# A change to a kernel

A Trainium2 kernel in raw Bass. Each change is traced through the code before it is run; then its result is given, and at the end why.

## The inputs

From the reference program:

~~~python
D_MODEL = 2048
BATCH = 1
SEQ = 512
DEPTH = 1
DEC_BATCH = 8
DEC_SEQ = 1
PAST_LEN = 2048
PAGE_SIZE = 128
HEAD_DIM = 128
N_HEADS = D_MODEL // HEAD_DIM
N_KV_HEADS = 4
KV_GROUP = N_HEADS // N_KV_HEADS
ATT_WIDTH = N_HEADS * HEAD_DIM
KV_WIDTH = N_KV_HEADS * HEAD_DIM
IDX_HEADS = 16
IDX_DIM = 128
IDX_SCALE = (IDX_HEADS * IDX_DIM) ** -0.5
TOPK_MAX = 256
Q_BLOCK = 128
POOL_WINDOWS = (2, 4, 8, 16)
POOL_GROUPS = 4
POOL_WIDTH = D_MODEL // 2
POOL_GROUP_DIM = POOL_WIDTH // POOL_GROUPS
POOL_STATE = max(POOL_WINDOWS) - 1
ROPE_THETA = 10000.0
EPS = 1e-6
IN_SIZES = (ATT_WIDTH, KV_WIDTH, KV_WIDTH, IDX_HEADS * IDX_DIM, IDX_DIM, IDX_HEADS,
            ATT_WIDTH, POOL_WIDTH, POOL_WIDTH, D_MODEL, D_MODEL)
IN_WIDTH = sum(IN_SIZES)
kernel_name = 'dsa_pool_gated_hybrid_step'
_drawn_inputs = setup_inputs
def setup_inputs(seed: int = 0) -> dict:
    key = jax.random.key(seed)
    ks = jax.random.split(key, 20)
    f = jnp.float32
    n_pages = PAST_LEN // PAGE_SIZE
    n_used = DEC_BATCH * n_pages
    n_pool = n_used + max(n_used // 4, 1)
    def nrm(k, shape, s):
        return jax.random.normal(k, shape, f) * s
    page_table = jax.random.permutation(ks[8], n_pool)[:n_used].reshape(DEC_BATCH, n_pages).astype(jnp.int32)
    return {
        'x_prompt': nrm(ks[0], (BATCH, SEQ, D_MODEL), 1.0),
        'x_sample': nrm(ks[1], (DEC_BATCH, DEC_SEQ, D_MODEL), 1.0),
        'c_prompt': nrm(ks[2], (BATCH, D_MODEL), 1.0),
        'c_sample': nrm(ks[3], (DEC_BATCH, D_MODEL), 1.0),
        'cache_k': nrm(ks[4], (DEPTH, n_pool, PAGE_SIZE, N_KV_HEADS, HEAD_DIM), 1.0),
        'cache_v': nrm(ks[5], (DEPTH, n_pool, PAGE_SIZE, N_KV_HEADS, HEAD_DIM), 1.0),
        'cache_kidx': nrm(ks[6], (DEPTH, n_pool, PAGE_SIZE, IDX_DIM), 1.0),
        'state_pool': nrm(ks[7], (DEPTH, DEC_BATCH, POOL_STATE, POOL_WIDTH), 1.0),
        'page_table': page_table,
        'g_norm': 1.0 + nrm(ks[9], (DEPTH, D_MODEL), 0.01),
        'w_ada': nrm(ks[10], (DEPTH, D_MODEL, 3 * D_MODEL), 0.5 * D_MODEL ** -0.5),
        'b_ada': nrm(ks[11], (DEPTH, 3 * D_MODEL), 0.01),
        'w_in': nrm(ks[12], (DEPTH, D_MODEL, IN_WIDTH), D_MODEL ** -0.5),
        'w_pool': nrm(ks[13], (DEPTH, POOL_GROUPS, POOL_GROUP_DIM, POOL_GROUP_DIM), POOL_GROUP_DIM ** -0.5),
        's_pool': 1.0 + nrm(ks[14], (DEPTH, POOL_WIDTH), 0.1),
        'w_a_proj': nrm(ks[15], (DEPTH, ATT_WIDTH, D_MODEL), ATT_WIDTH ** -0.5),
        'w_b_proj': nrm(ks[16], (DEPTH, POOL_WIDTH, D_MODEL), POOL_WIDTH ** -0.5),
        'w_out': nrm(ks[17], (DEPTH, D_MODEL, D_MODEL), D_MODEL ** -0.5),
        'g_final': 1.0 + nrm(ks[18], (D_MODEL,), 0.01),
    }
def setup_inputs(seed=0):
    import zlib
    import numpy as np
    out = dict(_drawn_inputs(seed))
    spreads = {}
    factors = {'g_norm': 5.916, 'b_ada': 4.969, 'g_final': 5.658}
    for name, (base, spread) in spreads.items():
        noise = np.random.default_rng([zlib.crc32(name.encode()), seed]).standard_normal(out[name].shape)
        drawn = base * np.exp(spread * noise) if base else spread * noise
        out[name] = __import__('jax').numpy.asarray(drawn.astype(out[name].dtype))
    for name, factor in factors.items():
        out[name] = (out[name] * factor).astype(out[name].dtype)
    return out
~~~

## The kernel

This version passes the check below. Parts that the changes do not touch are left out, as marked.

~~~python
from contextlib import ExitStack
import numpy as np
import concourse.bass as bass
import concourse.mybir as mybir
F32 = mybir.dt.float32
F32R = mybir.dt.float32r
BF16 = mybir.dt.bfloat16
U32 = mybir.dt.uint32
I32 = mybir.dt.int32
ALU = mybir.AluOpType
ACT = mybir.ActivationFunctionType
AX = mybir.AxisListType
P = 128
D = 2048
KT = D // P
SEQ = 512
NB = 8
TOK = SEQ + NB
HALF = TOK // 2
# ... lines 20 to 40 left out
RING_USE = [RING_AT[:u].count(RING_AT[u]) for u in range(ADA_UNITS)]
RING_LAST = [max(u for u in range(ADA_UNITS) if RING_AT[u] == i) for i in range(RING)]
STAGES = 8
STAGE_ADA = [RING_AT.count(i) for i in range(STAGES)]
Q_A, Q_B, Q_C, Q_D, Q_E, Q_F1, Q_F2, Q_G, Q_END = 0, 9, 13, 29, 37, 53, 61, 69, 77
# ... lines 46 to 49 left out
class Chain:
    def __init__(self, eng, sem):
        self.eng, self.sem, self.base, self.k, self.per = eng, sem, 0, 0, None
    def count(self, ins):
        ins.then_inc(self.sem, 1)
        self.k += 1
    def step(self, ins):
        self.count(ins)
        self.eng.wait_ge(self.sem, self.at + self.k)
    at = 0
    def enter(self, i, first, per):
        self.base += self.k
        self.at = self.base + (i - first) * per
# ... lines 63 to 66 left out
        self.at, self.k = self.base, 0
ROW_GROUPS = (slice(0, 5, 4), slice(1, 2, 1), slice(2, 3, 1), slice(3, 4, 1))
def build(nc, t, out):
# ... lines 70 to 76 left out
    def at(name, off, shape, dt=F32):
        size = int(np.prod(shape[1:])) * (2 if dt == BF16 else 4)
        assert off + size <= 229368 - BASE, (name, off, size)
        return nc.alloc_sbuf_tensor_at(name, shape, dt, offset=BASE + off)
    act_hi = at("act_hi", 0, [P, KT, TOK], F32R)
    act_lo = at("act_lo", 33280, [P, KT, TOK], F32R)
    square_dump = at("square_dump", 33280, [P, D])
    raw = [at(f"raw{p}", 66560 + 8192 * p, [P, 2048]) for p in range(2)]
    whi = [at(f"whi{p}", 82944 + 8192 * p, [P, 2048], F32R) for p in range(2)]
    wlo = [at(f"wlo{p}", 99328 + 8192 * p, [P, 2048], F32R) for p in range(2)]
    A0 = 115712
    ident = at("ident", A0, [P, P])
    identb = at("identb", A0 + 512, [P, P], BF16)
    misc = at("misc", A0 + 768, [P, 512])
    qSm = at("qSm", A0 + 2816, [P, 528])
    sgaS = at("sgaS", A0 + 5376, [P, HEADS, NB])
    attS = at("attS", A0 + 5888, [P, HEADS, NB])
    A1 = A0 + 6400
# ... lines 95 to 101 left out
    H = at("H", A2 + 40960, [P, KT, TOK])
    modb = [at(f"modb{c}", A2 + 74240 + 2048 * c, [P, 512]) for c in range(2)]
    cWide = at("cWide", A2, [P, KT, 32])
    mA = at("mA", TAIL, [P, KT, 9])
    mB = at("mB", TAIL + 576, [P, KT, 9])
# ... lines 107 to 112 left out
    cosT = at("cosT", A3 + 8192, [P, TOK])
    sinT = at("sinT", A3 + 10272, [P, TOK])
    kiT = at("kiT", A3 + 12352, [P, TOK])
    accS = at("accS", A3 + 14432, [P, 1280])
    reluP = at("reluP", A3 + 19552, [P, 1280])
    qiT = [at(f"qiT{p}", A3 + 24672 + 2080 * p, [P, TOK]) for p in range(2)]
    swp = at("swp", A3 + 28832, [P, TOK])
    ebuf = at("ebuf", A3 + 30912, [P, TOK])
    wiT = at("wiT", A3 + 32992, [HEADS, TOK])
    kT = at("kT", A2, [P, KVH, TOK])
# ... lines 123 to 125 left out
    silu_ga = at("silu_ga", BG, [P, HEADS, TOK])
    ktok = at("ktok", A3 + 52224, [P, 4, 512])
    stok = at("stok", A3 + 60416, [NB, 2, 512])
    vT = [at(f"vT{p}", A3 + 64512 + 2080 * p, [P, TOK]) for p in range(2)]
# ... lines 130 to 143 left out
    pool_hi = at("pool_hi", A2, [P, 8, TOK], F32R)
    pool_lo = at("pool_lo", A2 + 16640, [P, 8, TOK], F32R)
    big1 = at("big1", A2, [P, KT, TOK])
    big2 = at("big2", A2 + 33280, [P, KT, TOK])
# ... lines 148 to 150 left out
    ub = [at(f"ub{p}", Z0 + 12288 + 2112 * p, [P, 16 + SEQ]) for p in range(2)]
    ext = [at(f"ext{p}", Z0 + 16512 + 512 * p, [P, NB, 16]) for p in range(2)]
    win = [at(f"win{p}", Z0 + 17536 + 2112 * p, [P, 16 + SEQ]) for p in range(2)]
    pooled = at("pooled", Z0 + 21760, [P, 2, TOK])
# ... lines 155 to 157 left out
    Z = A2 + 66560
    e_back = at("e_back", Z, [P, TOK])
    s_back = at("s_back", Z + 2080, [P, TOK])
# ... lines 161 to 163 left out
    ptf = at("ptf", TAIL + 2816, [NB, PAGES])
    pti = at("pti", TAIL + 2880, [NB, PAGES], I32)
    ksel = at("ksel", Z + 5216, [P, 2, 512])
    vsel = at("vsel", Z + 9312, [P, 2, 512])
    rowf = at("rowf", A1, [NB, 6, 256])
    kselT = at("kselT", A1, [P, KVH, 256])
    pS = at("pS", A1 + 4096, [P, 256])
    pST = at("pST", A1 + 5120, [P, 64])
    oS = at("oS", A1 + 5376, [P, P])
    att_stage = [at(f"att_stage{s}", Z + 5216 + 2048 * s if s < 4 else A1 + 2048 * (s - 4), [P, SEQ])
                 for s in range(STAGES)]
    gate_wide = at("gate_wide", Z, [P, KT, 32])
    gate_part = at("gate_part", Z + 2048, [P, 512])
# ... lines 177 to 190 stand in the diff
    ss = misc[:, 72:80]
    rstd = misc[:, 80:88]
    mxq = misc[:, 88:92]
    nmq = misc[:, 92:96]
    sumq = misc[:, 96:100]
    rq = misc[:, 100:104]
    wiq = misc[:, 104:152]
# ... lines 198 to 204 stand in the diff
    eps = misc[:, 400:401]
    lane = misc[:, 403:404]
    sum4 = misc[:, 404:413]
    qiS_rows = qiS[:].rearrange("p (r x) -> p r x", x=144)[:, :, 0:P].rearrange("p r (j c) -> p r j c", c=32)
    vS = misc[:, 480:512].rearrange("p (k b) -> p k b", b=NB)
    acc = [ctx.enter_context(nc.psum_tensor(f"acc{p}", [P, 2, 512], F32)) for p in range(2)]
    ps = ctx.enter_context(nc.psum_tensor("ps", [P, 4, 512], F32))
    accv = [a[:, :, 0:HALF] for a in acc]
    modT = [acc[g % 2][:, 1, 128:200].rearrange("p (m t b) -> p m t b", m=2, b=9) for g in range(4)]
    xsT = acc[0][:, 1, 0:128].rearrange("p (t b) -> p t b", b=NB)
    att_dram = nc.dram_tensor("att_dram", (HEADS, P, SEQ), F32).ap()
    gate_dram = nc.dram_tensor("gate_dram", (NB + 1, D), F32).ap()
    raw_landed = [sem(f"raw_landed{p}") for p in range(2)]
# ... lines 218 to 220 left out
    unit_done = [sem(f"unit_done{p}") for p in range(2)]
    acc_free = [sem(f"acc_free{p}") for p in range(2)]
    S = sem
# ... lines 224 to 226 left out
    def quarter(w, kq, c):
        return w[kq * 512:(kq + 1) * 512, bass.ds(c, 512)].rearrange("(k p) n -> p k n", p=P)
# ... lines 229 to 232 left out
    def _(sp):
        def load(q, p, src, first=False):
            if not first:
                sp.wait_ge(lo_ready[p], q)
            k, n = src.shape[1], src.shape[2]
            dst = raw[p][:, 0:k * n].rearrange("p (k n) -> p k n", n=n)
            sp.dma_start(dst, src).then_inc(raw_landed[p], 16)
        def load_ada(u):
            if RING_USE[u]:
                former = max(v for v in range(u) if RING_AT[v] == RING_AT[u])
                sp.wait_ge(S("ring_done"), former + 1)
            sp.dma_start(ring[RING_AT[u]][:].rearrange("p (k n) -> p k n", n=512),
                         quarter(w_ada, u % 4, 512 * ADA_CHUNKS[u // 4])).then_inc(stage_landed[RING_AT[u]], 16)
        for n, (dst, src) in enumerate((
                         (rows_cs[:], t["c_sample"].rearrange("b (t p) -> (b t) p", p=P)),
                         (rows_cp[:], t["c_prompt"].rearrange("b (t p) -> (b t) p", p=P)),
                         (ident[:], t["k_ident"]),
# ... lines 250 to 256 stand in the diff
            if n == 2:
                load_ada(0)
        sp.dma_start(pgi[:], t["page_table"].rearrange("(o b) n -> o b n", o=1).broadcast_to([P, NB, PAGES])
                     ).then_inc(S("pages_landed"), 16)
        for u in range(ADA_UNITS):
            if u >= 1:
                load_ada(u)
            if u == ADA_UNITS - 4:
                sp.wait_ge(S("ring_done"), RING_LAST[0] + 1)
                load(Q_A, 0, cols(w_in, C_WI), first=True)
            if u == 1:
                sp.dma_start(xs[:], t["x_sample"].rearrange("b s d -> (b s) d")).then_inc(S("xs_landed"), 16)
            if 2 <= u < 6:
# ... lines 270 to 272 left out
        load(Q_A, 1, cols(w_in, C_KI), first=True)
# ... lines 274 to 276 left out
        with sp.Fori(0, 8) as i:
# ... lines 278 to 292 left out
        with sp.Fori(1, HEADS) as h:
# ... lines 294 to 318 left out
        with sp.Fori(Q_E + 1, Q_F1) as q:
# ... lines 320 to 323 left out
        with sp.Fori(1, 8) as i:
# ... lines 325 to 329 left out
        for k in range(KT):
# ... lines 331 to 343 left out
        for n in range(2, 2 * 8):
            load(Q_F2 + n // 2, n % 2, cols(w_a, P * n))
            if n == 4:
                sp.wait_ge(S("att_split"), KT)
                load_gate_bias(0)
            c, part = divmod(n - 4, 3)
            if n >= 4 and part < 2:
                load_gate_unit(4 * c + 2 * part)
                load_gate_unit(4 * c + 2 * part + 1)
            if n >= 7 and part == 0:
                sp.wait_ge(S("gate_row_ready"), c)
                sp.dma_start(gate_dram[:, 512 * (c - 1):512 * c], gate_row[:]).then_inc(S("gate_stored"), 16)
                load_gate_bias(c)
        for kq in range(2):
            load(Q_G, kq, quarter(w_out, kq, 0))
        sp.wait_ge(S("gate_used"), 16)
        sp.dma_start(ys[:], t["x_sample"].rearrange("b s d -> (b s) d")).then_inc(S("g_landed"), 16)
# ... lines 361 to 366 stand in the diff
        sp.dma_start(gate_p[:], gate_dram[0:1, :].broadcast_to([P, D])).then_inc(S("g_landed"), 16)
        sp.dma_start(gate_s[:], gate_dram[1:NB + 1, :]).then_inc(S("g_landed"), 16)
        sp.dma_start(gfin[:], t["g_final"].rearrange("(o d) -> o d", o=1).broadcast_to([P, D])
                     ).then_inc(S("g_landed"), 16)
        sp.dma_start(xch[:], t["x_prompt"][0, :, 0:512].rearrange("(t p) n -> p t n", p=P)
# ... lines 372 to 377 stand in the diff
                         ).then_inc(S("xch_landed"), 16)
        for n, i in enumerate((0, 4, 1, 2, 3)):
            sp.wait_ge(S("y_ready"), n + 1)
            sp.wait_ge(S("y_scaled"), n + 1)
            dst, src = (out["y_p"][i * P:(i + 1) * P, :], yrow[:, i, :]) if i < 4 else (out["y_s"], ys[:])
            sp.dma_start(dst, src).then_inc(S("out_y"), 16)
        sp.wait_ge(S("out_y"), 5 * 16)
    @block.gpsimd
    def _(pool):
        def low_part(p, a, b):
            return nc.gpsimd.tensor_tensor(wlo[p][:, a:b], raw[p][:, a:b], whi[p][:, a:b].bitcast(F32), ALU.subtract)
        def lo(q, p, n=2048):
            pool.wait_ge(hi_ready[p], q + 1)
# ... lines 391 to 395 left out
        with pool.Fori(Q_A + 1, Q_B + 1) as q:
# ... lines 397 to 406 left out
        pool.wait_ge(S("act_lo_ready"), KT)
# ... lines 408 to 422 left out
        with pool.Fori(1, HEADS) as h:
# ... lines 424 to 428 left out
        with pool.Fori(Q_D + 1, Q_E) as q:
            lo(q, 0)
            lo(q, 1)
        with pool.Fori(Q_E, Q_F1) as q:
# ... lines 433 to 457 left out
        with pool.Fori(Q_F2 + 1, Q_G) as q:
            lo(q, 0)
            lo(q, 1)
        with pool.Fori(Q_G, Q_END) as q:
            lo(q, 0)
            lo(q, 1)
    @block.scalar
    def _(act):
        def hi(q, p, first=False, n=2048):
            act.wait_ge(raw_landed[p], 16 * (q + 1))
            if not first:
                act.wait_ge(unit_done[p], q)
            nc.scalar.copy(whi[p][:, 0:n], raw[p][:, 0:n]).then_inc(hi_ready[p], 1)
        def root(n, c, summed, count):
# ... lines 472 to 478 stand in the diff
            act.wait_ge(S(f"x_landed{i}") if i < 4 else S("xs_landed"), 16)
            done = 0 if i == 4 else i + 1
            if done:
                act.wait_ge(S("ss_ready"), done)
            nc.scalar.activation(square_dump[0:n, :], x, ACT.Square, accum_out=ss[0:n, i:i + 1]
                                 ).then_inc(S("ss_ready"), 1)
            if i == 4:
                act.wait_ge(S("eps_ready"), 1)
            root(n, slice(i, i + 1), S("ss_ready"), done + 1)
        def x_columns(i):
            act.wait_ge(S("xT_done"), i + 1)
            for j in range(2):
                last = nc.scalar.copy(H[:, 4 * j:4 * j + 4, i * P:(i + 1) * P],
                                      ps[:, j, :].rearrange("p (k n) -> p k n", n=P))
            last.then_inc(S("xT_act"), 1)
        def mod_rows(c):
# ... lines 495 to 497 left out
            nc.scalar.copy(modb[c % 2][:], acc[c % 2][:, 0, :]).then_inc(S("mod_rows"), 1)
        def act_high(g):
            for k in range(4 * g, 4 * g + 4):
                act.wait_ge(S("H_ready"), k + 1)
                nc.scalar.copy(act_hi[:, k, :], H[:, k, :]).then_inc(S("act_hi_ready"), 1)
# ... lines 503 to 521 left out
        hi(Q_A, 0, first=True)
# ... lines 523 to 525 left out
        hi(Q_A, 1, first=True)
        act_high(3)
        def relu_scores(h, first=False):
# ... lines 529 to 539 left out
        relu_scores(0, first=True)
        with act.Fori(1, 8) as i:
# ... lines 542 to 545 left out
        def chunk_keys(u):
# ... lines 547 to 549 left out
            nc.scalar.copy(kiTc[u % 4][:].rearrange("p (c r) -> p r c", r=4),
# ... lines 551 to 570 left out
        def body_c(h, first=False):
            q = Q_C + h
            hi(q + 1, 0)
            if not first:
                act.wait_ge(S("attn_T"), h)
                nc.scalar.copy(probT[:, 0:512], ps[:, 0, :]).then_inc(S("pt_act"), 1)
            hi(q + 1, 1)
            act.wait_ge(unit_done[1], q + 1)
# ... lines 579 to 588 left out
            if not first:
                act.wait_ge(S("attn_evac"), h)
                act.dma_start(att_dram[bass.ds(h - 1, 1)].rearrange("o p n -> (o p) n"), silu_ga[:, h - 1, 0:SEQ]
                              ).then_inc(S("att_stored"), 16)
        body_c(0, first=True)
        with act.Fori(1, HEADS) as h:
            body_c(h)
        act.wait_ge(S("attn_T"), HEADS)
        nc.scalar.copy(probT[:, 0:512], ps[:, 0, :]).then_inc(S("pt_act"), 1)
        act.wait_ge(S("attn_evac"), HEADS)
        act.dma_start(att_dram[HEADS - 1], silu_ga[:, HEADS - 1, 0:SEQ]).then_inc(S("att_stored"), 16)
        for g in range(4):
# ... lines 601 to 606 left out
            for j in range(2):
                act.wait_ge(unit_done[j], q + 2)
# ... lines 609 to 613 left out
                nc.scalar.copy(pool_hi[:, 2 * g + j, :], s_back[:]).then_inc(S("pool_hi_ready"), 1)
        act.wait_ge(S("pg_ready"), 8)
        def merge_b(j, first=False, n=1024):
# ... lines 617 to 622 left out
        merge_b(0, first=True)
        with act.Fori(1, KT - 1) as j:
            merge_b(j)
        merge_b(KT - 1, n=2048)
        act.wait_ge(S("smb_ready"), KT)
        def att_high(k):
            act.wait_ge(stage_landed[k % STAGES], 16 * (STAGE_ADA[k % STAGES] + k // STAGES + 1))
            nc.scalar.copy(act_hi[:, k, 0:SEQ], att_stage[k % STAGES][:])
            nc.scalar.copy(act_hi[:, k, SEQ:TOK], attS[:, k, :]).then_inc(S("att_hi_ready"), 1)
# ... lines 632 to 634 left out
        for n in range(2 * (Q_F2 - Q_F1) + 1):
# ... lines 636 to 642 left out
            if n == 2 * (Q_F2 - Q_F1):
                act.wait_ge(unit_done[1], Q_F2)
# ... lines 645 to 653 left out
            if 0 <= n - 5 < NB:
                act.wait_ge(S("sa_T"), n - 4)
                nc.scalar.copy(kselT[:, 0:2, :].rearrange("p a n -> p (a n)"), ps[:, 0, :]).then_inc(S("sa_ka"), 1)
                if n - 4 < NB:
                    new_rows(ksel, out["k_s"], n - 4, S("ksel_new"))
                if n > 5:
                    act.wait_ge(S("sa_pv"), n - 5)
                new_rows(vsel, out["v_s"], n - 5, S("vsel_new"))
        for k in range(8, KT):
            att_high(k)
        with act.Fori(Q_F2, Q_G - 1) as q:
            hi(q + 1, 0)
            hi(q + 1, 1)
        hi(Q_G, 0)
        act.wait_ge(unit_done[1], Q_G)
        for k in range(KT):
            act.wait_ge(S("m_ready"), k + 1)
# ... lines 671 to 685 stand in the diff
                else:
                    act.wait_ge(S("ys_added"), c + 1)
                    src, parts = ys[:, bass.ds(512 * c, 512)], NB
                if not (first and n == 0):
                    act.wait_ge(S("ssy_ready"), 5 * c + n)
                nc.scalar.activation(sq_dump[0:parts, :], src, ACT.Square,
                                     accum_out=ssq[0:parts, i, bass.ds(c, 1)]).then_inc(S("ssy_ready"), 1)
                if final and i:
                    norm_group(n - 1)
        def norm_group(g):
            rows = ROW_GROUPS[g]
            root(P, rows, S("ssy_sum"), g + 1)
            act.wait_ge(S("rstd_ready"), g + 1)
# ... lines 699 to 701 left out
        act.wait_ge(S("sm_zero"), 2)
        out_squares(0, first=True)
        with act.Fori(1, 3) as c:
# ... lines 705 to 707 left out
    def _(dve):
        v = nc.vector
        chain = Chain(dve, sem("dve_chain"))
        step = chain.step
        def inverse_root(n, c, count):
            var, root, tmp = ss[0:n, c], rstd[0:n, c], newton[0:n, c]
            dve.wait_ge(S("root_ready"), count)
            step(v.tensor_scalar(var, var, 1.0 / D, EPS, ALU.mult, ALU.add))
            step(v.reciprocal(root, root))
            step(v.tensor_tensor(tmp, root, root, ALU.mult))
            step(v.tensor_tensor(tmp, tmp, var, ALU.mult))
            step(v.tensor_scalar(tmp, tmp, -0.5, 1.5, ALU.mult, ALU.add))
            return v.tensor_tensor(root, root, tmp, ALU.mult)
# ... lines 721 to 727 stand in the diff
        step(last)
        pg = pgf[:].rearrange("p n b -> p (n b)")
        step(v.scalar_tensor_tensor(pg, pg, 32.0, lane.broadcast_to([P, 4 * NB]), ALU.mult, ALU.add))
        v.tensor_copy(pgr[:], pg).then_inc(S("pgr_ready"), 1)
        dve.wait_ge(S("rows_T"), 1)
        v.tensor_copy(cT[:, :, 1:9], ps[:, 0, 0:128].rearrange("p (b t) -> p t b", b=NB))
        v.tensor_copy(bT, ps[:, 1, 16:64])
        v.tensor_copy(misc[:, 48:72], ps[:, 1, 64:88])
        step(v.tensor_copy(cT[:, :, 0], ps[:, 1, 0:16]))
        v.tensor_copy(cWide[:, :, 0:NB + 1], cT).then_inc(S("cT_ready"), 1)
        step(inverse_root(NB, slice(4, 5), 1))
        v.tensor_scalar(xs[:], xs[:], rstd[0:NB, 4:5], None, ALU.mult).then_inc(S("xs_ready"), 1)
        def x_hat(i):
            step(inverse_root(P, slice(i, i + 1), i + 2))
# ... lines 742 to 751 left out
        v.tensor_copy(H[:, :, SEQ:TOK], xsT).then_inc(S("xs_ready"), 1)
# ... lines 753 to 759 left out
        def act_low(k):
            dve.wait_ge(S("act_hi_ready"), k + 1)
            v.tensor_tensor(act_lo[:, k, :], H[:, k, :], act_hi[:, k, :].bitcast(F32), ALU.subtract
                            ).then_inc(S("act_lo_ready"), 1)
        def modulate(g):
            def per_tok(a):
                return a[:, 4 * g:4 * g + 4].unsqueeze(2).broadcast_to([P, 4, 9])
            ks = slice(4 * g, 4 * g + 4)
# ... lines 768 to 771 left out
            step(v.tensor_tensor(H[:, ks, SEQ:TOK], H[:, ks, SEQ:TOK], mA[:, ks, 1:9], ALU.mult))
            step(v.tensor_tensor(H[:, ks, SEQ:TOK], H[:, ks, SEQ:TOK], mB[:, ks, 1:9], ALU.add))
            for k in range(4 * g, 4 * g + 4):
                v.tensor_scalar(H[:, k, 0:SEQ], H[:, k, 0:SEQ], mA[:, k, 0:1], mB[:, k, 0:1], ALU.mult, ALU.add
# ... lines 776 to 786 left out
        dve.wait_ge(S("act_lo_ready"), KT)
# ... lines 788 to 790 left out
        def rope(q, p, fills, dst, ready, ready_n):
            dve.wait_ge(unit_done[p], q + 1)
# ... lines 793 to 799 left out
        dve.wait_ge(unit_done[0], Q_A + 1)
# ... lines 801 to 807 left out
        def add_scores(h, first=False):
# ... lines 809 to 816 left out
        def index_query(i, p, first=False):
# ... lines 818 to 821 left out
            v.tensor_copy(qiS_rows[:, :, :, bass.ds(h, 1)],
                          qiT[p][:, SEQ:TOK].rearrange("p (r j) -> p r j", j=4).unsqueeze(3))
        index_query(0, 0, first=True)
# ... lines 825 to 830 left out
        index_query(0, 1, first=True)
        add_scores(0, first=True)
        with dve.Fori(1, 8) as i:
# ... lines 834 to 851 left out
        for j in range(8):
# ... lines 853 to 857 left out
            else:
                dve.wait_ge(unit_done[p], q + 1)
                dve.wait_ge(S("kv_T"), j - 1)
                v.tensor_copy(vS[:, j - 4, :], acc[p][:, 1, SEQ - HALF:HALF])
# ... lines 862 to 882 left out
        def evac(h, hp1):
            dve.wait_ge(S("attn_pv"), hp1)
            dve.wait_ge(S("sga_ready"), hp1)
            v.tensor_tensor(silu_ga[:, h, 0:SEQ], ps[:, 3, :], silu_ga[:, h, 0:SEQ], ALU.mult
# ... lines 887 to 891 left out
        def body_c(h, first=False):
# ... lines 893 to 896 left out
            chain.count(v.tensor_copy(qSm[:, 0:512].rearrange("p (b x) -> p b x", x=64)[:, :, bass.ds(kv * 12 + h, 1)],
                                      qT[:, SEQ:TOK].unsqueeze(2)))
# ... lines 899 to 902 left out
            chain.count(v.tensor_copy(idxS[:, bass.ds(8 * h, 8)], idx8[:]))
# ... lines 904 to 911 left out
            v.tensor_copy(sgaS[:, h, :], silu_ga[:, h, SEQ:TOK]).then_inc(S("sga_ready"), 1)
# ... lines 913 to 927 left out
        body_c(0, first=True)
        chain.leave(1)
        with dve.Fori(1, HEADS) as h:
# ... lines 931 to 940 left out
        for g, w in enumerate(WINDOWS):
            for p in range(2):
                j = 2 * g + p
                dve.wait_ge(unit_done[p], Q_D + 2 * g + 1)
                if j >= 2:
                    dve.wait_ge(S("u_T"), j - 1)
                v.tensor_copy(ub[p][:, 16:16 + HALF], acc[p][:, 0, 0:HALF])
                v.tensor_copy(ub[p][:, 16 + HALF:16 + SEQ], acc[p][:, 1, 0:SEQ - HALF])
                v.tensor_copy(ext[p][:, :, 15:16], acc[p][:, 1, SEQ - HALF:HALF].unsqueeze(2)).then_inc(acc_free[p], 1)
# ... lines 950 to 955 left out
                while s < w:
                    step(v.tensor_tensor(win[n % 2][:, 2 * s - 1:], src[:, 2 * s - 1:], src[:, s - 1:16 + SEQ - s],
# ... lines 958 to 963 left out
                v.tensor_tensor(pooled[:, p, 0:16], r[:, 0:16], ub[p][:, 16:32], ALU.subtract)
                v.scalar_tensor_tensor(pooled[:, p, 16:SEQ], src[:, 32:16 + SEQ], 1.0 / w, ub[p][:, 32:16 + SEQ],
                                       ALU.mult, ALU.subtract)
                step(v.tensor_reduce(wsum8[:], ext[p][:, :, 16 - w:16], AX.X, ALU.add))
                v.scalar_tensor_tensor(pooled[:, p, SEQ:TOK], wsum8[:], 1.0 / w, ext[p][:, :, 15], ALU.mult,
                                       ALU.subtract).then_inc(S("pooled_ready"), 1)
# ... lines 970 to 974 left out
            for p in range(2):
# ... lines 976 to 988 left out
                v.tensor_tensor(pool_lo[:, j, :], s_back[:], pool_hi[:, j, :].bitcast(F32), ALU.subtract
                                ).then_inc(S("pool_ready"), 1)
        dve.wait_ge(S("out_pool"), 9 * 16)
        with dve.Fori(0, KT) as j:
# ... lines 993 to 996 left out
            chain.count(v.tensor_scalar(e_back[:], e_back[:], 1.0, None, ALU.add))
            step(v.max_index(idx8[:], max8[0:NB], a))
            v.reciprocal(s_back[:], e_back[:]).then_inc(S("smb_ready"), 1)
            chain.count(v.tensor_copy(idxS[:, bass.ds(8 * j + 128, 8)], idx8[:]))
            step(v.match_replace(a, max8[0:NB], a, TAKEN))
            dve.wait_ge(S("smb_ready"), j + 1)
            dve.wait_ge(unit_done[1], Q_E + j + 1)
            v.tensor_tensor(halves(big2[:, j, :]), accv[1], halves(s_back[:]), ALU.mult).then_inc(acc_free[1], 1)
        chain.leave(KT)
# ... lines 1006 to 1019 left out
        def att_low(k):
            dve.wait_ge(S("att_hi_ready"), k + 1)
            v.tensor_tensor(act_lo[:, k, 0:SEQ], att_stage[k % STAGES][:], act_hi[:, k, 0:SEQ].bitcast(F32), ALU.subtract)
            v.tensor_tensor(act_lo[:, k, SEQ:TOK], attS[:, k, :], act_hi[:, k, SEQ:TOK].bitcast(F32), ALU.subtract
                            ).then_inc(S("att_split"), 1)
        for n in range(2 * (Q_F2 - Q_F1) + 1):
# ... lines 1026 to 1033 left out
            if n == 2 * (Q_F2 - Q_F1):
                for k in range(KT):
# ... lines 1036 to 1065 left out
        dve.wait_ge(S("att_split"), KT)
        dve.wait_ge(S("sma_ready"), KT)
        step(v.memset(gate_wide[:], 0.0))
        v.tensor_copy(gate_wide[:, :, 0:NB + 1], cT).then_inc(S("gate_wide_ready"), 1)
        for j in range(KT):
            i, p = j // 2, j % 2
            dve.wait_ge(unit_done[p], Q_F2 + i + 1)
            v.tensor_tensor(halves(big1[:, j, :]), accv[p], halves(big1[:, j, :]), ALU.mult).then_inc(acc_free[p], 1)
            dve.wait_ge(acc_free[p], N_F2 + i + 1)
            v.tensor_tensor(big2[:, j, :], big1[:, j, :], big2[:, j, :], ALU.add).then_inc(S("m_ready"), 1)
            c, part = divmod(j - 3, 3)
            if j >= 3 and part == 1 and c < 4:
                dve.wait_ge(S("gate_used"), 4 * c + 4)
                if c:
                    dve.wait_ge(S("gate_summed"), c)
                v.tensor_copy(gate_part[:], ps[:, 0, :]).then_inc(S("gate_part_ready"), 1)
            if j >= 3 and part == 2 and c < 4:
# ... lines 1083 to 1097 stand in the diff
            y = yrow[:, i, bass.ds(512 * c, 512)]
# ... lines 1099 to 1107 stand in the diff
            y = ys[:, bass.ds(512 * c, 512)]
            v.tensor_tensor(y, y, srow[0:NB, :], ALU.add).then_inc(S("ys_added"), 1)
        def times_g(c, order):
            for n, i in enumerate(order):
                dve.wait_ge(S("ssy_ready"), 5 * c + n + 1)
# ... lines 1113 to 1123 stand in the diff
            v.tensor_reduce(ss[:, rows], ssq[:, rows, :], AX.X, ALU.add).then_inc(S("ssy_sum"), 1)
            if g < 3:
                final_rows(g + 1)
            inverse_root(P, rows, 6 + g).then_inc(S("rstd_ready"), 1)
            dve.wait_ge(S("rstd_ready"), g + 1)
            for i in range(rows.start, rows.stop, rows.step):
                y, parts = (yrow[:, i, :], P) if i < 4 else (ys[:], NB)
                v.scalar_tensor_tensor(y[:, 1536:2048], y[:, 1536:2048], rstd[0:parts, i:i + 1],
                                       gfin[0:parts, 1536:2048], ALU.mult, ALU.mult)
# ... lines 1133 to 1150 stand in the diff
            later_rows(c)
            times_g(c, (0, 4, 1, 2, 3))
        chain.leave(2)
        later_rows(3, final=True)
    @block.tensor
    def _(pe):
        mm = nc.tensor.matmul
        def tile(q, p, fills, kt=KT, hi_=act_hi, lo_=act_lo, parts=None, free=True, between=None,
                 early=None):
            if free:
                pe.wait_ge(acc_free[p], fills)
            if early is None:
                pe.wait_ge(lo_ready[p], q + 1)
            else:
                pe.wait_ge(S("lo_early"), early)
            for k in range(kt):
# ... lines 1167 to 1170 left out
                wh, wl = whi[p][:, k * P:(k + 1) * P], wlo[p][:, k * P:(k + 1) * P]
                for n, (w, x) in enumerate(((wh, hi_), (wh, lo_), (wl, hi_))):
                    for a in range(2):
                        last = mm(acc[p][:, a, 0:HALF], w, x[:, k, a * HALF:(a + 1) * HALF],
                                  start=(k == 0 and n == 0), stop=(k == kt - 1 and n == 2))
                if k == kt - 1:
                    last.then_inc(unit_done[p], 1)
                if between is not None and k % 4 == 3:
                    between(k // 4)
        def cond_chunk(c):
            for u in range(4 * c, 4 * c + 4):
                pe.wait_ge(stage_landed[RING_AT[u]], 16 * (RING_USE[u] + 1))
                for k in range(4):
                    last = mm(acc[c % 2][32 * k:32 * k + 32, 0, :], cWide[:, 4 * (u % 4) + k, :],
                              ring[RING_AT[u]][:, k * 512:(k + 1) * 512],
# ... lines 1186 to 1192 stand in the diff
        tr(ps[:, 1, 64:88], rows_gs[:], ident[0:24, 0:24]).then_inc(S("rows_T"), 1)
        pe.wait_ge(S("cT_ready"), 1)
        def mod_columns(c):
            pe.wait_ge(S("mod_rows"), c + 1)
            if c == 0:
                pe.wait_ge(S("xs_ready"), 2)
            part, g = divmod(ADA_CHUNKS[c], 4)
            if g >= 2:
                pe.wait_ge(S("H_ready"), 4 * g - 7)
            for m in range(4):
                last = mm(modT[g][:, part, m, :], modb[c % 2][:, m * P:(m + 1) * P], sum4, start=True, stop=True)
            last.then_inc(S("mod_T"), 1)
        for n in range(len(ADA_CHUNKS)):
# ... lines 1206 to 1208 left out
            if n == 0:
                pe.wait_ge(S("xs_ready"), 1)
                for k in range(KT):
                    last = tr(xsT[:, k, :], xs[:, k * P:(k + 1) * P], ident[0:NB, 0:NB])
                last.then_inc(S("xs_T"), 1)
            if n in (1, 2, 3, 4):
# ... lines 1215 to 1219 left out
                for k in range(KT):
# ... lines 1221 to 1228 left out
        def score(h, p):
            pe.wait_ge(S("qi_ready"), h + 1)
            pe.wait_ge(S("idx_relu"), h)
            for b in (1, 2, 3):
                last = mm(ps[:, b - 1, 0:(b + 1) * P], qiT[p][:, b * P:(b + 1) * P], kiT[:, 0:(b + 1) * P],
# ... lines 1234 to 1239 left out
        mm(ps[:, 3, 48:56], eye8[:], wiT[:, SEQ:TOK], start=True, stop=True)
        tr(ps[0:NB, 1, 0:P], kiT[:, SEQ:TOK], ident[:])
# ... lines 1242 to 1247 left out
        with pe.Fori(1, 8) as i:
# ... lines 1249 to 1267 left out
        def round_scores(k):
# ... lines 1269 to 1272 left out
            for j in range(4):
                last = mm(ps[32 * j:32 * j + 32, 3, :], qiS[:, 128 * r + 32 * j:128 * r + 32 * j + 32], kiTc[j][:],
                          start=(r == 0), stop=(r == 1))
            last.then_inc(S("si_qk"), 1)
        def block_sum(n, width=512):
# ... lines 1278 to 1280 left out
            mm(ps[0:NB, 1, 0:width], wiD, reluS[:, 0:width], start=True, stop=True).then_inc(S("si_hr"), 1)
# ... lines 1282 to 1305 left out
        for r in range(2):
            for j in range(4):
                last = mm(ps[32 * j:32 * j + 32, 3, 0:1], qiS[:, 128 * r + 32 * j:128 * r + 32 * j + 32],
                          kiT[:, SEQ + 4 * r + j:SEQ + 4 * r + j + 1], start=(r == 0), stop=(r == 1))
        last.then_inc(S("si_qk"), 1)
        pe.wait_ge(S("kv_evac"), 8)
        for kv in range(KVH):
            tr(ps[0:NB, 0, kv * P:(kv + 1) * P], kT[:, kv, SEQ:TOK], ident[:])
# ... lines 1314 to 1326 left out
        def values(hp1):
# ... lines 1328 to 1330 left out
            for kb in range(4):
                n = PT_AT[kb, kb]
                last = mm(ps[:, 3, kb * P:512], vcur[:, kb, :], probT[:, n * P:(n + 4 - kb) * P],
                          start=(kb == 0), stop=(kb == 3))
            last.then_inc(S("attn_pv"), 1)
        def logits(h):
            pe.wait_ge(S("q_ready"), h + 1)
            for b in range(4):
                bank, c = S_AT[b]
                o = ps[:, bank, c:c + (b + 1) * P]
                mm(o, identb[:], maskb[:, OFF[b]:OFF[b] + (b + 1) * P], start=True, stop=False)
                last = mm(o, qT[:, b * P:(b + 1) * P],
                          kT[:].rearrange("p k n -> p (k n)")[:, bass.ds((h // 4) * TOK, (b + 1) * P)]
# ... lines 1344 to 1347 left out
        with pe.Fori(1, HEADS) as h:
# ... lines 1349 to 1356 left out
        def last_rows(j):
            p = j % 2
            pe.wait_ge(S("u_ready"), j + 1)
            tr(ps[0:STATE, p, 128:256], ub[p][:, 16 + SEQ - STATE:16 + SEQ], ident[:])
            tr(ps[0:NB, p, 256:384], ext[p][:, :, 15], ident[:]).then_inc(S("u_T"), 1)
        for g in range(4):
# ... lines 1363 to 1376 left out
            for p in range(2):
# ... lines 1378 to 1384 left out
                for a in range(2):
                    for c in range(2):
                        last = mm(ps[:, 2 + a, 0:HALF], wpool[:, g, c, p * P:(p + 1) * P],
# ... lines 1388 to 1392 left out
        with pe.Fori(1, KT) as j:
# ... lines 1394 to 1407 left out
        def sample_logits(b):
            pe.wait_ge(S("sa_ka"), b + 1)
            pe.wait_ge(S("sa_kd"), b + 1)
            for kv in range(KVH):
                last = mm(ps[32 * kv:32 * kv + 32, 2, 0:256], qSm[:, 64 * b + 16 * kv:64 * b + 16 * kv + 32],
# ... lines 1413 to 1419 left out
        def sample_values(b):
# ... lines 1421 to 1427 left out
            for hf in range(2):
                for kv in range(KVH):
                    last = mm(ps[32 * kv:32 * kv + 32, 3, 64:192], pST[:, 16 * hf + 4 * kv:16 * hf + 4 * kv + 32],
# ... lines 1431 to 1450 left out
        def gate_product(u):
# ... lines 1452 to 1456 left out
            for k in range(4):
                last = mm(ps[32 * k:32 * k + 32, 0, :], gate_wide[:, 4 * (u % 4) + k, :],
                          gate_unit[u % 2][:, k * 512:(k + 1) * 512], start=(u % 4 == 0), stop=(u % 4 == 3))
            last.then_inc(S("gate_used"), 1)
        def gate_sum(c):
            pe.wait_ge(S("gate_part_ready"), c + 1)
            if c:
                pe.wait_ge(S("gate_row_ready"), c)
            mm(ps[0:NB + 1, 1, :], sum4, gate_part[:], start=True, stop=True).then_inc(S("gate_summed"), 1)
        def gate_steps(n, quarter_done):
            c, part = divmod(n - 3, 3)
            if n < 3 or c >= 4:
                return
            if part < 2 and quarter_done in (1, 3):
                gate_product(4 * c + 2 * part + quarter_done // 2)
            if part == 2 and quarter_done == 1:
                gate_sum(c)
        tile(Q_F2, 0, N_F2, parts=S("att_split"))
        for n in range(1, 2 * 8):
# ... lines 1476 to 1484 stand in the diff
            else:
                products = [(kq, i) for kq in range(4) for i in order]
            for kq, i in products:
                q, p = Q_G + 2 * c + kq // 2, kq % 2
                if i == order[0]:
                    pe.wait_ge(lo_ready[p], q + 1)
                if kq == 0:
                    if not first and i == 4:
                        pe.wait_ge(S("srow_ready"), c)
                    elif not first:
                        pe.wait_ge(S("y_free"), 4 * c - 3 + i)
# ... lines 1496 to 1525 stand in the diff
        out_chunk(3, final=True)
    ctx.close()
_INS = ['x_prompt', 'x_sample', 'c_prompt', 'c_sample', 'cache_k', 'cache_v', 'cache_kidx', 'state_pool', 'page_table',
        'g_norm', 'w_ada', 'b_ada', 'w_in', 'w_pool', 's_pool', 'w_a_proj', 'w_b_proj', 'w_out', 'g_final']
_OUTS = [('y_p', (SEQ, D), (1, SEQ, D)), ('y_s', (NB, D), (NB, 1, D)),
         ('k_p', (SEQ, 512), (1, 1, SEQ, KVH, P)), ('v_p', (SEQ, 512), (1, 1, SEQ, KVH, P)),
         ('kidx_p', (SEQ, P), (1, 1, SEQ, P)), ('pool_p', (STATE, PW), (1, 1, STATE, PW)),
         ('k_s', (NB, 512), (1, NB, 1, KVH, P)), ('v_s', (NB, 512), (1, NB, 1, KVH, P)),
         ('kidx_s', (NB, P), (1, NB, 1, P)), ('pool_s', (NB, STATE, PW), (1, NB, STATE, PW))]
def shape_constants():
    pos = np.concatenate([np.arange(SEQ), np.full(NB, PAST)]).astype(np.float32)
# ... lines 1537 to 1549 stand in the diff
        "k_sum4": np.array([[float(r % 32 == b) for b in range(NB + 1)] for r in range(P)], np.float32),
        "k_lane": (np.arange(P) % 32).astype(np.float32).reshape(P, 1),
        "k_tri": np.where(np.arange(P)[None, :] > np.arange(P)[:, None], np.float32(MASKED), np.float32(0.0)),
    }
def kernel(**inputs):
    from concourse import bacc
    from concourse.bass_utils import run_bass_kernel_spmd
    nc = bacc.Bacc("TRN2", target_bir_lowering=False, num_devices=1)
    arrays = {n: np.ascontiguousarray(inputs[n]) for n in _INS}
    arrays.update(shape_constants())
    t = {n: nc.dram_tensor("in_" + n, a.shape, mybir.dt.from_np(a.dtype), kind="ExternalInput").ap()
         for n, a in arrays.items()}
    out = {n: nc.dram_tensor("out_" + n, shape, F32, kind="ExternalOutput").ap() for n, shape, _ in _OUTS}
    build(nc, t, out)
    r = run_bass_kernel_spmd(nc, [{"in_" + n: a for n, a in arrays.items()}], core_ids=[0])
    return tuple(r.results[0]["out_" + n].reshape(full) for n, _, full in _OUTS)
~~~

## The check

Each version is built for the chip and then run in the instruction-level simulator with its race detector on. The run must end, and the outputs must be finite and agree with the reference within bounds. A version can fail by a data race, a semaphore race, a deadlock, NaN or inf, wrong values, a read of memory that it has not written, or a refusal by the build. The simulator fills memory that was never written with NaN and refuses most reads of bytes that still belong to an earlier tile.

## Change 1, to the kernel above

~~~diff
--- before.py
+++ after.py
@@ -177,14 +177,14 @@
     gate_unit = [at("gate_unit0", Z + 5216, [P, 2048]), at("gate_unit1", A1, [P, 2048])]
     gate_row = at("gate_row", TAIL + 1664, [NB + 1, 512])
     yrow = at("yrow", A2, [P, 4, D])
-    sm = at("sm", Z, [P, KT, P], F32R)
+    sm = at("sm", Z, [P, KT, 32])
     gate_p = at("gate_p", A2 + 33280, [P, D])
     gate_s = at("gate_s", A2 + 41472, [NB, D])
     gfin = at("gfin", A2 + 49664, [P, D])
     xch = at("xch", A2 + 57856, [P, 4, 512])
     sq_dump = at("sq_dump", Z + 8192, [P, 512])
     ssq = at("ssq", Z + 10240, [P, 5, 4])
-    srow = at("srow", A0 + 2816, [2 * NB, 512])
+    srow = at("srow", A0 + 2816, [P, 512])
     bT = misc[:, 0:48]
     gT = misc[:, 48:64]
     spT = misc[:, 64:72]
@@ -198,7 +198,6 @@
     rcnt = misc[:, 152:216]
     own8 = misc[:, 216:224]
     wiD = misc[:, 224:232]
-    sel8 = misc[0:16, 414:478]
     cT = misc[:, 240:384].rearrange("p (t b) -> p t b", b=9)
     newton = misc[:, 384:392]
     max8 = misc[:, 392:400]
@@ -250,7 +249,6 @@
                          (rows_b[:], t["b_ada"].rearrange("b (t p) -> (b t) p", p=P)),
                          (rows_gs[0:16, :], t["g_norm"].rearrange("b (t p) -> (b t) p", p=P)),
                          (rows_gs[16:24, :], t["s_pool"].rearrange("b (t p) -> (b t) p", p=P)),
-                         (sel8, t["k_sel"]),
                          (rcnt, t["k_rcnt"]), (tri[:], t["k_tri"]), (lane, t["k_lane"]),
                          (own8, t["k_own"]), (sum4, t["k_sum4"]))):
             sp.dma_start(dst, src).then_inc(S("tables_landed"), 16)
@@ -361,6 +359,7 @@
         sp.wait_ge(S("gate_row_ready"), 4)
         sp.dma_start(gate_dram[:, 512 * 3:512 * 4], gate_row[:]).then_inc(S("gate_stored"), 16)
         for kq in range(2, 4):
+            sp.wait_ge(S("sample_used"), kq - 1)
             load(Q_G + 1, kq - 2, quarter(w_out, kq, 0))
         sp.wait_ge(S("sm_ready"), 1)
         sp.wait_ge(S("gate_stored"), 4 * 16)
@@ -372,6 +371,7 @@
                      ).then_inc(S("xch_landed"), 16)
         with sp.Fori(1, 4) as c:
             for kq in range(4):
+                sp.wait_ge(S("sample_used"), 4 * c + (kq - 1))
                 load(Q_G + 2 * c + kq // 2, kq % 2, quarter(w_out, kq, 512 * c))
             sp.wait_ge(S("y_added"), 4 * c)
             sp.dma_start(xch[:], t["x_prompt"][0, :, bass.ds(512 * c, 512)].rearrange("(t p) n -> p t n", p=P)
@@ -472,7 +472,7 @@
             act.wait_ge(summed, count)
             nc.scalar.activation(rstd[0:n, c], ss[0:n, c], ACT.Sqrt, bias=eps[0:n, :],
                                  scale=1.0 / D).then_inc(S("root_ready"), 1)
-        act.wait_ge(S("tables_landed"), 12 * 16)
+        act.wait_ge(S("tables_landed"), 11 * 16)
         nc.scalar.copy(identb[:], ident[:]).then_inc(S("identb_ready"), 1)
         def squares(i):
             n, x = (P, x_tok[:, i, :]) if i < 4 else (NB, xs[:])
@@ -671,15 +671,12 @@
             nc.scalar.copy(act_hi[:, k, :], big2[:, k, :]).then_inc(S("m_hi_ready"), 1)
             if k == 3:
                 hi(Q_G, 1)
-        act.wait_ge(S("sm_zero"), 1)
-        nc.scalar.copy(sm[:, :, 0:NB], big2[:, :, SEQ:TOK]).then_inc(S("sm_hi_ready"), 1)
         def out_squares(c, first=False, final=False):
             for q in (Q_G + 2 * c, Q_G + 2 * c + 1):
                 if not (final and q == Q_END - 1):
                     hi(q + 1, 0)
                     hi(q + 1, 1)
-            order = (0, 1, 2, 3, 4) if first else (0, 4, 1, 2, 3)
-            for n, i in enumerate(order):
+            for n, i in enumerate((0, 4, 1, 2, 3)):
                 if i < 4:
                     act.wait_ge(S("y_added"), 4 * c + i + 1)
                     src, parts = yrow[:, i, bass.ds(512 * c, 512)], P
@@ -721,7 +718,7 @@
         v.memset(eps, EPS).then_inc(S("eps_ready"), 1)
         step(v.memset(cWide[:], 0.0))
         dve.wait_ge(S("pages_landed"), 16)
-        dve.wait_ge(S("tables_landed"), 12 * 16)
+        dve.wait_ge(S("tables_landed"), 11 * 16)
         for i in range(4):
             g = slice(32 * i, 32 * i + 32)
             last = v.tensor_copy(pgf[g], pgi[g, :, i::4].rearrange("p b n -> p n b"))
@@ -1083,15 +1080,15 @@
                 dve.wait_ge(S("gate_summed"), c + 1)
                 dve.wait_ge(S("gate_bias_landed"), 16 * (c + 1))
                 v.tensor_tensor(gate_row[:], ps[0:NB + 1, 1, :], gate_row[:], ALU.add).then_inc(S("gate_row_ready"), 1)
-        v.memset(sm[:].bitcast(F32), 0.0).then_inc(S("sm_zero"), 1)
+        v.memset(sm[:], 0.0).then_inc(S("sm_zero"), 1)
         v.memset(ssq[:], 0.0).then_inc(S("sm_zero"), 1)
+        dve.wait_ge(S("sm_zero"), 1)
+        dve.wait_ge(S("m_ready"), KT)
+        v.tensor_copy(sm[:, :, 0:NB], big2[:, :, SEQ:TOK]).then_inc(S("sm_ready"), 1)
         for k in range(KT):
             dve.wait_ge(S("m_hi_ready"), k + 1)
             v.tensor_tensor(act_lo[:, k, :], big2[:, k, :], act_hi[:, k, :].bitcast(F32), ALU.subtract
                             ).then_inc(S("m_split"), 1)
-        dve.wait_ge(S("sm_hi_ready"), 1)
-        v.tensor_tensor(sm[:, :, NB:2 * NB], big2[:, :, SEQ:TOK], sm[:, :, 0:NB].bitcast(F32), ALU.subtract
-                        ).then_inc(S("sm_ready"), 1)
         dve.wait_ge(S("g_landed"), 64)
         def out_rows(c, i, done, count):
             dve.wait_ge(done, count)
@@ -1099,9 +1096,9 @@
             v.tensor_tensor(y, ps[:, i, :], gate_p[:, bass.ds(512 * c, 512)], ALU.mult).then_inc(S("y_free"), 1)
             dve.wait_ge(S("y_free"), 4 * c + i + 1)
             v.tensor_tensor(y, y, xch[:, i, :], ALU.add).then_inc(S("y_added"), 1)
-        def sample_halves(c, done, count):
-            dve.wait_ge(done, count)
-            v.tensor_copy(srow[:], acc[0][0:16, 0, :]).then_inc(S("srow_ready"), 1)
+        def sample_halves(c):
+            dve.wait_ge(S("sample_used"), 4 * c + 4)
+            v.tensor_copy(srow[:], acc[0][:, 0, :]).then_inc(S("srow_ready"), 1)
         def sample_rows(c):
             dve.wait_ge(S("srow_mm"), c + 1)
             step(v.tensor_tensor(srow[0:NB, :], acc[0][0:NB, 1, :], gate_s[:, bass.ds(512 * c, 512)], ALU.mult))
@@ -1113,11 +1110,13 @@
                 y, parts = (yrow[:, i, bass.ds(512 * c, 512)], P) if i < 4 else (ys[:, bass.ds(512 * c, 512)], NB)
                 v.tensor_tensor(y, y, gfin[0:parts, bass.ds(512 * c, 512)], ALU.mult)
         dve.wait_ge(S("xch_landed"), 16)
-        for i in range(4):
-            out_rows(0, i, S("y_mm"), i + 1)
-        sample_halves(0, unit_done[1], Q_G + 2)
+        out_rows(0, 0, S("y_mm"), 1)
+        sample_halves(0)
+        out_rows(0, 1, S("y_mm"), 2)
         sample_rows(0)
-        times_g(0, (0, 1, 2, 3, 4))
+        out_rows(0, 2, S("y_mm"), 3)
+        out_rows(0, 3, unit_done[1], Q_G + 2)
+        times_g(0, (0, 4, 1, 2, 3))
         def norm_group(g):
             rows = ROW_GROUPS[g]
             dve.wait_ge(S("ssy_ready"), 15 + 2 + g)
@@ -1133,18 +1132,18 @@
                 v.tensor_scalar(y[:, 1024:1536], y[:, 1024:1536], rstd[0:parts, i:i + 1], None, ALU.mult
                                 ).then_inc(S("y_ready"), 1)
         def final_rows(i):
-            out_rows(3, i, *((S("y_mm"), 14 + i) if i < 3 else (unit_done[1], Q_END)))
+            out_rows(3, i, *((S("y_mm"), 10 + i) if i < 3 else (unit_done[1], Q_END)))
         def later_rows(c, final=False):
             dve.wait_ge(S("xch_landed"), 16 * (c + 1))
-            sample_halves(c, S("y_mm"), 4 * c + 1)
-            out_rows(c, 0, S("y_mm"), 4 * c + 2)
+            sample_halves(c)
+            out_rows(c, 0, S("y_mm"), 3 * c + 1)
             sample_rows(c)
             if final:
                 for g in range(4):
                     norm_group(g)
             else:
-                out_rows(c, 1, S("y_mm"), 4 * c + 3)
-                out_rows(c, 2, S("y_mm"), 4 * c + 4)
+                out_rows(c, 1, S("y_mm"), 3 * c + 2)
+                out_rows(c, 2, S("y_mm"), 3 * c + 3)
                 out_rows(c, 3, unit_done[1], Q_G + 2 * c + 2)
         with dve.Fori(1, 3) as c:
             chain.enter(c, 1, 1)
@@ -1186,7 +1185,7 @@
                               start=(u % 4 == 0), stop=(u % 4 == 3))
                 last.then_inc(S("ring_done"), 1)
         tr = nc.tensor.transpose
-        pe.wait_ge(S("tables_landed"), 12 * 16)
+        pe.wait_ge(S("tables_landed"), 11 * 16)
         tr(ps[:, 0, 0:128], rows_cs[:], ident[:])
         tr(ps[:, 1, 0:16], rows_cp[:], ident[0:16, 0:16])
         tr(ps[:, 1, 16:64], rows_b[:], ident[0:48, 0:48])
@@ -1476,9 +1475,9 @@
             tile(Q_F2 + n // 2, n % 2, N_F2 + n // 2, between=lambda part: gate_steps(n, part))
         def sample_sum(c):
             pe.wait_ge(S("srow_ready"), c + 1)
-            mm(acc[0][0:64, 1, :], sel8, srow[:], start=True, stop=True).then_inc(S("srow_mm"), 1)
+            mm(acc[0][0:NB + 1, 1, :], sum4, srow[:], start=True, stop=True).then_inc(S("srow_mm"), 1)
         def out_chunk(c, first=False, final=False):
-            order = (0, 1, 2, 3, 4) if first else (4, 0, 1, 2, 3)
+            order = (0, 4, 1, 2, 3) if first else (4, 0, 1, 2, 3)
             if final:
                 products = [(kq, i) for kq in (0, 1) for i in order]
                 products += [(kq, i) for tiles in ((4, 0, 1), (2,), (3,)) for kq in (2, 3) for i in tiles]
@@ -1496,30 +1495,30 @@
                     elif i in (0, 4):
                         pe.wait_ge(acc_free[0], N_G)
                         pe.wait_ge(S("attS_ready"), NB)
+                if first and i == 4 and kq == 0:
+                    pe.wait_ge(S("sm_ready"), 1)
                 for kk in range(4):
                     k = 4 * kq + kk
+                    if i == 4:
+                        last = mm(acc[0][32 * kk:32 * kk + 32, 0, :], sm[:, k, :], raw[p][:, kk * 512:(kk + 1) * 512],
+                                  start=(kq == 0), stop=(kq == 3))
+                        continue
                     if first and i == 0:
                         pe.wait_ge(S("m_split"), k + 1)
-                    if first and i == 4 and k == 0:
-                        pe.wait_ge(S("sm_ready"), 1)
                     wh, wl = (w[p][:, kk * 512:(kk + 1) * 512] for w in (whi, wlo))
+                    s = slice(i * P, (i + 1) * P)
+                    trio = ((act_hi[:, k, s], wh), (act_hi[:, k, s], wl), (act_lo[:, k, s], wh))
+                    for n, (x, w) in enumerate(trio):
+                        last = mm(ps[:, i, :], x, w, start=(k == 0 and n == 0), stop=(k == KT - 1 and n == 2))
+                if i == 4:
+                    last.then_inc(S("sample_used"), 1)
+                if kq == 3 and i != order[-1]:
                     if i < 4:
-                        s = slice(i * P, (i + 1) * P)
-                        trio = ((act_hi[:, k, s], wh), (act_hi[:, k, s], wl), (act_lo[:, k, s], wh))
-                        o = ps[:, i, :]
-                    else:
-                        trio = ((sm[:, k, :], wh), (sm[:, k, :], wl))
-                        o = acc[0][:, 0, :]
-                    for n, (x, w) in enumerate(trio):
-                        last = mm(o, x, w, start=(k == 0 and n == 0), stop=(k == KT - 1 and n == len(trio) - 1))
-                if kq == 3 and i != order[-1]:
-                    last.then_inc(S("y_mm"), 1)
-                    if not first and i == 0:
+                        last.then_inc(S("y_mm"), 1)
+                    if i == (1 if first else 0):
                         sample_sum(c)
                 if i == order[-1]:
                     last.then_inc(unit_done[p], 1)
-            if first:
-                sample_sum(c)
         out_chunk(0, first=True)
         with pe.Fori(1, 3) as c:
             out_chunk(c)
@@ -1537,13 +1536,10 @@
     inv = (10000.0 ** (-np.arange(64) / 64)).astype(np.float32)
     ang = pos[None, :] * inv[:, None]
     cos, sin = np.cos(ang).astype(np.float32), np.sin(ang).astype(np.float32)
-    sel = np.zeros((16, 64), np.float32)
-    for r in range(16):
-        sel[r, r % 8] = 1.0
     cnt = np.stack([np.minimum(np.arange(16) + 1, w) for w in WINDOWS]).astype(np.float32)
     return {
         "k_cos": np.concatenate([cos, cos]), "k_sin": np.concatenate([sin, -sin]),
-        "k_ident": np.eye(P, dtype=np.float32), "k_sel": sel,
+        "k_ident": np.eye(P, dtype=np.float32),
         "k_rcnt": np.ascontiguousarray(np.broadcast_to((1.0 / cnt).astype(np.float32).reshape(1, 64), (P, 64))),
         "k_own": np.array([[float(r // 32 == b % 4 and r % 32 // 16 == b // 4) for b in range(NB)] for r in range(P)],
                           np.float32),
~~~

### Trace

1. The hunks in order.
- `sm` shrinks from F32R `[P, KT, P]` to F32 `[P, KT, 32]` at `Z`; `srow` grows from 16 to 128 partitions.
- `sel8` and its table go, and the `tables_landed` targets fall from 12 to 11.
- SP gains `sample_used` waits before `w_out` loads into `raw`.
- ACT loses the wait on `sm_zero` 1 and the copy into `sm`; `out_squares` uses one order.
- DVE fills `sm` with one copy and raises `sm_ready` before the `m_split` loop; the `sm_hi_ready` wait goes.
- `sample_halves` waits on `sample_used` and copies all of `acc[0]` bank 0; `y_mm` targets change from four per chunk to three.
- PE does the sample product from raw fp32 weights into four 32-row groups of `acc[0]` bank 0, then sums with `sum4` into bank 1.

2. Tables. The list now holds rows_cs, rows_cp, ident, rows_b, two into rows_gs, rcnt, tri, lane, own8 and sum4: 11 DMAs. All three waits say `11 * 16`, so the count closes.

3. Shapes. `sm[:, k, :]` is [128, 32] and the moving slice of `raw[p]` is [128, 512]. Both are F32. The output is `acc[0][32 * kk:32 * kk + 32, 0, :]`, one bank, starting at 0/32/64/96, the form `cond_chunk` already builds. Each quadrant gets one `start` at kq 0 and accumulates through kq 3. The Trainium skill's PSUM page says the clear covers the bank times the quadrants written, so the groups do not clear each other. Row r of `sum4` is 1 where r % 32 == b, so the bank 1 result is the sum of four partials. Columns 8 to 31 of `sm` are zeroed by the memset, so `srow` is fully written and finite.

4. Does the memset of `sm` hit `gate_wide` (same `Z`, also 2048 bytes) while PE reads it? At j = 13, c = 3, DVE waits `gate_used` 16, which covers all gate products. The overlap is ordered. The new copy into `sm` waits `sm_zero` 1 and `m_ready` KT, and both are DVE increments ahead of it. `srow` over `qSm`: DVE waits `sample_used`, which PE raises after every sample logit.

5. Can a load overwrite `raw` under PE? In chunk 0, kq 2 waits for 1 and kq 3 for 2, the uses of raw[0] and raw[1]. For chunk c, kq 0 waits 4c - 1 (chunk c-1, kq 2), kq 1 waits 4c, kq 3 waits 4c + 2. At c = 3 these are 11 to 14, and the product order 4 first in each of kq 2 and 3 supplies them. Landing of the data is covered by `lo_ready[p]` at `order[0]`, which in each order comes no later than i = 4.

6. Counts. In chunk 0 the order is 0, 4, 1, 2, 3. `y_mm` reaches 1, 2, 3 for rows 0, 1, 2, and row 3 uses `unit_done[1]`. A middle chunk uses 3c + 1, 3c + 2, 3c + 3; the final one uses 10 + i. `sample_sum(0)` is issued after row 1's last product and waits `srow_ready` 1, which DVE gives after row 0 and `sample_used` 4. Neither needs `srow_mm`, so no cycle forms. Later chunks sum after row 0, and `srow_ready` c protects bank 0 at kq 0. ACT's order 0, 4, 1, 2, 3 matches DVE's production order in chunk 0.

7. Now the moved `sm_ready`. Its other waiter is SP: `sp.wait_ge(S("sm_ready"), 1)`, then `gate_stored` 64, then the DMAs into `gate_p`, `gate_s`, `gfin` and `xch`. Which memory is that? `big2` is at `A2 + 33280`, 16 rows of 2080 bytes, ending at A2 + 66560. `gate_p` starts at A2 + 33280, `gate_s` at 41472, `gfin` at 49664, `xch` at 57856. All four lie on `big2`.

8. In `big2` bytes: `gate_p` is 0 to 8192 (rows 0 to 3), `gate_s` 8192 to 16384 (rows 3 to 7), `gfin` 16384 to 24576 (rows 7 to 11), `xch` 24576 to 32768 (rows 11 to 15).

9. Readers of `big2` at that point are ACT's `nc.scalar.copy(act_hi[:, k, :], big2[:, k, :])` and DVE's `act_lo` subtraction, for k 0 to 15. Formerly `sm_ready` sat after the last subtraction and after `sm_hi_ready`, itself behind all ACT copies. So one wait covered every reader. Now it is raised before the first subtraction, and only `m_ready` KT and the zeroing precede it.

10. Does the new SP wait restore the order? Before `gate_p` SP has waited `sample_used` 2. PE gives that after kq 1, i = 4. Ahead of it PE has done kq 1, i = 0, which waits `m_split` k + 1 up to k = 7, so 8. `m_split` 8 implies `act_hi` for rows 0 to 7 as well. Thus `gate_p` and `gate_s` are safe.

11. Rows 8 to 15 are not covered. PE waits `m_split` 9 only at kq 2, after `sample_used` 2. `lo_ready[0]` and `lo_ready[1]` at Q_G + 1 depend on `hi(Q_G, 0)`, issued before the copies of `big2`, and `hi(Q_G, 1)`, issued after k = 3 only. `gate_stored` concerns `gate_row`, and `gate_row_ready` 4 precedes the split. No printed SP wait stands between `gate_stored` and these DMAs. The `gfin` DMA may therefore write rows 8 to 11, and `xch` rows 11 to 15, with DVE and ACT reads of them pending. `dve.wait_ge(S("g_landed"), 64)` stands after the loop and orders nothing for the writer.

12. Timing may hide it: PE needs many 512-column matmuls before `sample_used` 2, and DVE may finish the split in that time. That is luck of speed. A detector that follows semaphores sees an unordered DMA write against engine reads.

13. Forecast. Counts, shapes, PSUM groups and `raw` reuse close. The fault is the early `sm_ready`, which no longer shields `big2` rows 8 to 15 from the `gfin` and `xch` loads. A data race should be reported; wrong values would be only its consequence.

Verdict before the run: it fails with a data race (chance of passing: 5 in 100).

### Result

The version failed with a data race.

~~~text
RaceCondition: Single-core race (core 0)
WRITE(gfin_166) without proper synchronization with prior op READ(big2_122) which is DVE instruction #1294, but this WRITE is only synchronized with DVE instructions through #1293. The current op is SDMA packets on HWDGE queue of SP (qSPDynamicHW) engines 0,1,2,3,4,5,6,7,8,9,10,11,12,13,14,15 (#254 on engine 0).
Prior Instruction I-3488 : DVE TensorTensor wait:S[m_hi_ready]>=9 out=[dt.float32r@act_lo_50_set+4160:[[8320, 128], [1, 520]]] in=[dt.float32@big2_122_set+4160:[[8320, 128], [1, 520]], dt.float32@act_hi_49_set+4160:[[8320, 128], [1, 520]]] op=AluOpType.subtract  update:S[m_split]++1
Current Instruction I-550 :  SP DMACopy out=[dt.float32@gfin_166_set:[[2048, 128], [1, 2048]]] in=[dt.float32@in_g_final_set:[[0, 128], [1, 2048]]] queue=qSPDynamicHW mode=Copy oob_is_err=True cce_op=AluOpType.bypass single_packet=False ant_dge_precooked=True  update:S[g_landed]+=16
~~~

## Trying a fix

Step 11 found this. The `gfin` write is ordered only through DVE #1293; #1294, waiting `m_hi_ready` 9, reads `big2` at 4160 = 8 * 520, row 8. SP must also await `m_split` KT, covering DVE and ACT reads; returning `sm_ready` behind the loop would delay the sample product.

~~~diff
--- before.py
+++ after.py
@@ -363,4 +363,5 @@
             load(Q_G + 1, kq - 2, quarter(w_out, kq, 0))
         sp.wait_ge(S("sm_ready"), 1)
+        sp.wait_ge(S("m_split"), KT)
         sp.wait_ge(S("gate_stored"), 4 * 16)
         sp.dma_start(gate_p[:], gate_dram[0:1, :].broadcast_to([P, D])).then_inc(S("g_landed"), 16)
~~~

The sixteenth `m_split` follows every DVE subtraction, and each of those waited for ACT's copy of its row, so all four loads onto `big2` come after its readers. No cycle forms: the split needs nothing that SP issues after this wait. The remaining risk is a second fault in the new sample path that the early race hid; its counts for `sample_used`, `y_mm` and `srow_ready` close, so it weighs little. Chance of passing: 88 in 100.

The patched version passed the check.

The pass confirms that the added wait on `m_split` KT cures the fault, and that no further one stops this check; the patched version was not run on a chip. The early `sm_ready` for PE is kept. Given up is the overlap of the `gate_p` and `gate_s` loads with the later subtractions: step 10 found them ordered already. A wait placed after those two DMAs would also stand before `gfin` and `xch`.

## Why change 1 failed

The engines run in parallel and are ordered only through semaphores, as the Trainium skill's big-picture page says. Before the change `sm_ready` came from a DVE subtraction after the whole `m_split` loop, hence also after ACT's copies, and so shielded every row of `big2`. A chip has the same open order: an early load would corrupt `act_hi` or `act_lo`, though timing may spare it (not run).

The trace in hindsight. The forecast was right, by the right cause. Steps 7 to 11 decided it: the reuse of `big2` bytes, the lost shield of the late `sm_ready`, and the exact border between covered and uncovered rows. The recounts hold: 11 tables, `sample_used` 11 to 14 at c = 3, three `y_mm` per chunk, and the byte ranges of `gate_p`, `gate_s`, `gfin` and `xch`. The patched version bears out, for the checker, step 5's `raw` reuse and step 6's finding of no cycle, as both stay unchanged. The `xch` overlap of step 11 was a second instance; the same added wait stands before that load. Step 12's timing remark is an estimate, not run. Two side remarks were wrong, without effect on the forecast. In step 5, the `sample_used` targets 11 and 12 come from kq 2 and 3 of chunk 2, but 13 and 14 come from kq 0 and 1 of chunk 3; kq 2 and 3 of chunk 3 raise 15 and 16. In step 6, ACT's order does not match DVE's in chunk 0: DVE adds row 1 before `sample_rows(0)` raises `ys_added`. DVE needs nothing from ACT between the two, so no cycle follows.

To carry over. When a semaphore's increment moves earlier because one consumer needs less, list every other waiter on it and the buffers each then reads or overwrites, and check that the remaining waits cover every earlier access that conflicts, down to the last row.
